# A change to a kernel

A Trainium2 kernel in Tile. Each change is traced through the code before it is run; then its result is given, and at the end why.

## The inputs

From the reference program:

~~~python
D_MODEL = 2048
BATCH = 1
SEQ = 256
DEPTH = 1
CHUNK = 64
EPS = 1e-6
A_HEAD_DIM = 64
A_WIDTH = D_MODEL // 2
A_HEADS = A_WIDTH // A_HEAD_DIM
A_LEFT_CHUNKS = 8
A_BAND = (A_LEFT_CHUNKS + 1) * CHUNK
MAX_REL = 128
N_REL = 2 * MAX_REL + 1
B_WIDTH = D_MODEL - A_WIDTH
B_GROUPS = 8
B_GROUP_DIM = B_WIDTH // B_GROUPS
B_BLOCK = 128
IN_WIDTH = 3 * A_WIDTH + 2 * B_WIDTH
D_FF = 5504
N_MOD = 9
kernel_name = "hybrid_chunk_attn_gmlp_macaron_block"
_first_inputs = setup_inputs
_narrow_inputs = setup_inputs
~~~

The reference program's inputs, by name, type and shape:

~~~text
x: float32 [1, 256, 2048]
c: float32 [1, 2048]
w_ada: float32 [1, 2048, 18432]
b_ada: float32 [1, 18432]
ffn1_pre_g: float32 [1, 2048]
ffn1_post_g: float32 [1, 2048]
ffn1_w_gu: float32 [1, 2048, 11008]
ffn1_w_down: float32 [1, 5504, 2048]
mix_pre_g: float32 [1, 2048]
mix_post_g: float32 [1, 2048]
w_in: float32 [1, 2048, 5120]
rel_bias: float32 [1, 16, 257]
ln_v_g: float32 [1, 1024]
ln_v_b: float32 [1, 1024]
w_s: float32 [1, 8, 128, 128]
b_s: float32 [1, 8, 128]
g_out_a: float32 [1, 1024]
g_out_b: float32 [1, 1024]
w_out: float32 [1, 2048, 2048]
ffn2_pre_g: float32 [1, 2048]
ffn2_post_g: float32 [1, 2048]
ffn2_w_gu: float32 [1, 2048, 11008]
ffn2_w_down: float32 [1, 5504, 2048]
~~~

## The kernel

This version passes the check below.

~~~python
import itertools
import math
from contextlib import ExitStack
import numpy as np
import concourse.bass as bass
import concourse.tile as tile
from concourse import mybir
from concourse.masks import make_identity
from concourse._compat import with_exitstack
F32 = mybir.dt.float32
F32R = mybir.dt.float32r
AF = mybir.ActivationFunctionType
ALU = mybir.AluOpType
AX = mybir.AxisListType
P = 128
D = 2048
KT = D // P
S = 256
NT = S // P
FF = 5504
AW = 1024
HD = 64
GROUPS = 8
EPS = 1e-6
CH = 512
CHUNKS = [(c, min(CH, FF - c)) for c in range(0, FF, CH)]
MAX_REL = 128
MASKED = -1e30
HUGE = 3.0e38
V_PRE = (0, 16, 32)
V_POST = (48, 64, 80)
V_GA, V_GB, V_BS = 96, 104, 112
V_N = 120
SH, SC, GT = (0, 3, 6), (1, 4, 7), (2, 5, 8)
class Lazy:
    def __init__(self, tc, stack, name, bufs, before=None):
        self.args, self.before, self.pool = (tc, stack, name, bufs), before, None
    def tile(self, *args, **kw):
        if self.pool is None:
            if self.before:
                self.before()
            tc, stack, name, bufs = self.args
            self.pool = stack.enter_context(tc.tile_pool(name=name, bufs=bufs))
        return self.pool.tile(*args, **kw)
@with_exitstack
def block_kernel(ctx: ExitStack, tc: tile.TileContext, a: dict, out: bass.AP):
    nc = tc.nc
    PSUM = bass.MemoryType.PSUM
    const = ctx.enter_context(tc.tile_pool(name="const", bufs=1))
    yp = ctx.enter_context(tc.tile_pool(name="yp", bufs=1))
    hp = ctx.enter_context(tc.tile_pool(name="hp", bufs=1))
    wraw = ctx.enter_context(tc.tile_pool(name="wraw", bufs=3))
    wsp = ctx.enter_context(tc.tile_pool(name="wsp", bufs=4))
    adap = ctx.enter_context(tc.tile_pool(name="adap", bufs=2))
    sm = ctx.enter_context(tc.tile_pool(name="sm", bufs=4))
    pmm = ctx.enter_context(tc.tile_pool(name="pmm", bufs=6, space=PSUM))
    ptr = ctx.enter_context(tc.tile_pool(name="ptr", bufs=2, space=PSUM))
    uid = [0]
    def nm(s):
        uid[0] += 1
        return f"{s}_{uid[0]}"
    dr = ctx.enter_context(tc.tile_pool(name="dr", bufs=1, space=bass.MemoryType.DRAM))
    x_dram = dr.tile([S, D], F32, tag="x1", name="x1")
    xp = ctx.enter_context(tc.tile_pool(name="xp", bufs=1))
    def load_x(src):
        res = [xp.tile([P, D], F32, tag=f"x{t}", name=nm(f"x{t}")) for t in range(NT)]
        for t in range(NT):
            nc.sync.dma_start(res[t], src[t * P:(t + 1) * P, :])
        return res
    x = load_x(a["x"])
    c_bc = const.tile([P, D], F32, tag="c_bc", name="c_bc")
    nc.sync.dma_start(c_bc, a["c"].partition_broadcast(P))
    vec = const.tile([P, V_N], F32, tag="vec", name="vec")
    nc.sync.dma_start(vec, a["vec"])
    bada = const.tile([P, 9 * KT], F32, tag="bada", name="bada")
    nc.sync.dma_start(bada, a["b_ada"])
    ident = const.tile([P, P], F32, tag="ident", name="ident")
    make_identity(nc, ident)
    mhalf = const.tile([P, 1], F32, tag="mhalf", name="mhalf")
    nc.gpsimd.memset(mhalf, -0.5)
    mod = const.tile([P, 9 * KT], F32, tag="mod", name="mod")
    gmul = const.tile([P, 3 * KT], F32, tag="gmul", name="gmul")
    warm = sm.tile([P, 1], F32, tag="r", name="warm", bufs=8)
    nc.scalar.activation(warm, mhalf, AF.Silu)
    def mm3(ps, st, mv, start, stop):
        (ah, al), (wh, wl) = st, mv
        nc.tensor.matmul(ps, ah, wh, start=start, stop=False)
        nc.tensor.matmul(ps, ah, wl, start=False, stop=False)
        nc.tensor.matmul(ps, al, wh, start=False, stop=stop)
    def load(src, off, n):
        raw = wraw.tile([P, 2048], F32, tag="raw", name=nm("raw"))
        nc.sync.dma_start(raw[:, :n], src[off:off + P * n].rearrange("(p n) -> p n", p=P))
        return raw
    order = {"ada": (None, 0), "split": []}
    def after(inst, first):
        tc.add_manual_dep(inst.ins, first.ins.name, mybir.DependencyInfo(
            mybir.DependencyClass.NoSync, mybir.DependencyReason.DATA), reason="order")
    slots = {"seq": itertools.repeat(wsp), "hold": None}
    def use_slots(*parts, once=()):
        flat = lambda ps: [p for p, n in ps for _ in range(n)]
        slots["seq"] = itertools.chain(flat(once), itertools.cycle(flat(parts)))
    def slot():
        pool = next(slots["seq"])
        if pool is adap:
            st = adap.tile([P, D], F32R, tag="ada", name=nm("adas"))
            return st[:, :1024], st[:, 1024:]
        return (pool.tile([P, 1024], F32R, tag="hi", name=nm("hi")),
                pool.tile([P, 1024], F32R, tag="lo", name=nm("lo")))
    def split(raw):
        n = raw.shape[1]
        hi, lo = slot()
        i_hi = nc.scalar.copy(hi[:, :n], raw)
        i_lo = nc.vector.tensor_tensor(lo[:, :n], raw, hi[:, :n].bitcast(F32), op=ALU.subtract)
        order["last"] = (i_hi, i_lo)
        if order["split"]:
            on_act, on_dve = order["split"].pop(0)
            after(i_hi, on_act)
            after(i_lo, on_dve)
        return hi, lo
    def new_sums(tag, n):
        sums = sm.tile([P, n + 1], F32, tag=tag, name=nm(tag), bufs=2)
        nc.gpsimd.memset(sums[:, n:n + 1], EPS)
        return sums
    def square(junk, v, sums, i, width):
        return nc.scalar.activation(junk, v, AF.Square, scale=width ** -0.5, accum_out=sums[:, i:i + 1])
    def rstd(sums):
        ms = sm.tile([P, 1], F32, tag="ms", name=nm("ms"))
        nc.vector.tensor_reduce(ms, sums, axis=AX.X, op=ALU.add)
        r = sm.tile([P, 1], F32, tag="r", name=nm("r"), bufs=8)
        nc.gpsimd.tensor_tensor(r, ms, mhalf, op=ALU.pow)
        return r
    ada_queue = [(m, k) for m in (GT[0], SC[1], SH[1], SC[2], SH[2], GT[1], GT[2]) for k in range(KT)]
    def ada_block(m, kt, spare=None):
        if spare:
            st = yp.tile([P, D], F32, tag=spare, name=nm("ada"))
        else:
            st = adap.tile([P, D], F32, tag="ada", name=nm("ada"))
        i = m * KT + kt
        nc.sync.dma_start(st, a["w_ada"][i * P:(i + 1) * P, :])
        inst = nc.vector.tensor_tensor_reduce(
            out=st, in0=st, in1=c_bc, scale=1.0, scalar=bada[:, i:i + 1],
            op0=ALU.mult, op1=ALU.add, accum_out=mod[:, i:i + 1],
        )
        last, n = order["ada"]
        if n:
            after(inst, last)
            order["ada"] = (last, n - 1)
    def gain(i, k0, k1):
        nc.vector.scalar_tensor_tensor(
            out=gmul[:, i * KT + k0:i * KT + k1], in0=mod[:, SC[i] * KT + k0:SC[i] * KT + k1],
            scalar=1.0, in1=vec[:, V_PRE[i] + k0:V_PRE[i] + k1], op0=ALU.add, op1=ALU.mult,
        )
    tick_acc = [0.0, 0.0]
    def tick():
        tick_acc[0] += tick_acc[1]
        while tick_acc[0] >= 1.0:
            tick_acc[0] -= 1.0
            if ada_queue:
                ada_block(*ada_queue.pop(0))
    def flush_ada(m):
        while (m, KT - 1) in ada_queue:
            ada_block(*ada_queue.pop(0))
    def gate(i, factor, gp):
        col = sm.tile([P, KT], F32, tag="gcol", name=nm("gcol"), bufs=1)
        nc.vector.scalar_tensor_tensor(
            out=col, in0=mod[:, GT[i] * KT:(GT[i] + 1) * KT], scalar=factor,
            in1=vec[:, V_POST[i]:V_POST[i] + KT], op0=ALU.mult, op1=ALU.mult,
        )
        ps = ptr.tile([KT, P], F32, tag="tr", name=nm("gps"))
        nc.tensor.transpose(ps, col, ident)
        row = sm.tile([KT, P], F32, tag="xn", name=nm("grow"), bufs=2)
        nc.scalar.copy(row, ps)
        gd = dr.tile([KT, P], F32, tag=f"gd{i}", name=nm("gd"))
        nc.sync.dma_start(gd, row)
        g = gp.tile([P, D], F32, tag="gate", name=nm("gate"))
        nc.sync.dma_start(g, gd[:, :].rearrange("k p -> (k p)").partition_broadcast(P))
        return g
    def new_h():
        return (hp.tile([P, KT, S], F32R, tag="hhi", name=nm("hhi")),
                hp.tile([P, KT, S], F32R, tag="hlo", name=nm("hlo")))
    def split_act(h32, hi, lo):
        i_hi = nc.scalar.copy(hi, h32)
        return i_hi, nc.vector.tensor_tensor(lo, h32, hi.bitcast(F32), op=ALU.subtract)
    def pre(i, x, t, ssq, h):
        hi, lo = h
        r = rstd(ssq)
        ts = slice(t * P, (t + 1) * P)
        dg = sm.tile([P, P], F32, tag="xn", name=nm("dg"), bufs=2)
        nc.vector.tensor_scalar(dg, ident, r, None, op0=ALU.mult)
        for j in range(4):
            ps = ptr.tile([P, 4, P], F32, tag="tr", name=nm("xtp"))
            for q in range(4):
                nc.tensor.matmul(ps[:, q, :], x[t][:, (4 * j + q) * P:(4 * j + q + 1) * P], dg, start=True, stop=True)
            h32 = sm.tile([P, 4, P], F32, tag="h32", name=nm("h32"), bufs=2)
            for q in range(4):
                kt = 4 * j + q
                g1 = gmul[:, i * KT + kt:i * KT + kt + 1]
                s1 = mod[:, SH[i] * KT + kt:SH[i] * KT + kt + 1]
                if q:
                    nc.scalar.activation(h32[:, q, :], ps[:, q, :], AF.Identity, bias=s1, scale=g1)
                else:
                    nc.vector.tensor_scalar(h32[:, q, :], ps[:, q, :], g1, s1, op0=ALU.mult, op1=ALU.add)
            inst = split_act(h32, hi[:, 4 * j:4 * j + 4, ts], lo[:, 4 * j:4 * j + 4, ts])
            if t == 0:
                order["split"] += [inst] * 2
        order["ada"] = (inst[1], 2)
    def y_done(t, n, y, ysq, g, junk, behind=None):
        ns = slice(n * CH, (n + 1) * CH)
        inst = square(junk, y[t][:, ns], ysq[t], n, D)
        if behind:
            after(inst, behind[0])
        r = rstd(ysq[t]) if n == 3 else None
        nc.vector.tensor_tensor(y[t][:, ns], y[t][:, ns], g[:, ns], op=ALU.mult)
        return r
    def new_ysq():
        return [new_sums("ysq", 4) for _ in range(NT)]
    def post(x, t, y, r):
        xsq = new_sums("xsq", 4)
        for j in range(4):
            js = slice(j * CH, (j + 1) * CH)
            i_x = nc.vector.scalar_tensor_tensor(out=x[t][:, js], in0=y[t][:, js], scalar=r, in1=x[t][:, js], op0=ALU.mult, op1=ALU.add)
            junk = sm.tile([P, CH], F32, tag="xn", name=nm("junk"), bufs=2)
            i_sq = square(junk, x[t][:, js], xsq, j, D)
        if t == 0:
            order["split"] += [(i_sq, i_x)] * 2
        return xsq
    LEAD = 8
    def ffn(wgu, wdn, h, avp, ahp, plan, rate, gate_of, finish, lead=(), after_lead=(), ahead=None):
        hi, lo = h
        C = len(CHUNKS)
        ps_of, acc, act_of, stat = {}, {}, {}, {}
        def hst(kt, t):
            return hi[:, kt, t * P:(t + 1) * P], lo[:, kt, t * P:(t + 1) * P]
        def banks(n_tr=0):
            res = [pmm.tile([P, CH], F32, tag="mm", name=nm("gu")) for _ in range(4 - n_tr)]
            res += [ptr.tile([P, CH], F32, tag="tr", name=nm("gu")) for _ in range(n_tr)]
            return [[res[2 * b + t] for t in range(NT)] for b in range(2)]
        def gu_load(c, p):
            off, w = CHUNKS[c]
            return load(wgu, 2 * D * off + p * P * 4 * w, 4 * w)
        def visit(c, p, start, stop, bank_outer=False, raw=None):
            w = CHUNKS[c][1]
            raw = raw or gu_load(c, p)
            tick()
            sp = [split(raw[:, 2 * q * w:2 * (q + 1) * w]) for q in range(2)]
            todo = [(q, b, t) for q in range(2) for b in range(2) for t in range(NT)]
            if bank_outer:
                todo.sort(key=lambda v: (v[1], v[2], v[0]))
            for q, b, t in todo:
                mv = (sp[q][0][:, b * w:(b + 1) * w], sp[q][1][:, b * w:(b + 1) * w])
                mm3(ps_of[c][b][t][:, :w], hst(2 * p + q, t), mv, start and q == 0, stop and q == 1)
        def lead_chunk(c, sp):
            w = CHUNKS[c][1]
            ps_of[c] = banks()
            sp = list(sp)
            def mm(kt, t):
                for b in range(2):
                    mv = (sp[kt][0][:, b * w:(b + 1) * w], sp[kt][1][:, b * w:(b + 1) * w])
                    mm3(ps_of[c][b][t][:, :w], hst(kt, t), mv, kt == 0, kt == KT - 1)
            for kt in range(KT + LEAD):
                if kt < KT and kt >= len(sp):
                    raw = gu_load(c, kt // 2)
                    sp += [split(raw[:, 2 * q * w:2 * (q + 1) * w]) for q in range(2)]
                if kt < KT:
                    mm(kt, 0)
                if kt >= LEAD:
                    mm(kt - LEAD, 1)
        def spill(c):
            if c not in acc:
                if c >= 4:
                    tl = yp.tile([P, D], F32, tag=f"y{c - 4}", name=nm("acc"))
                    acc[c] = [[tl[:, (2 * b + t) * CH:(2 * b + t + 1) * CH] for t in range(NT)] for b in range(2)]
                else:
                    pr = (slots["hold"].tile([P, 1024], F32, tag="hi", name=nm("acc")),
                          slots["hold"].tile([P, 1024], F32, tag="lo", name=nm("acc")))
                    acc[c] = [[pr[b][:, t * CH:(t + 1) * CH] for t in range(NT)] for b in range(2)]
                for b in range(2):
                    for t in range(NT):
                        nc.scalar.copy(acc[c][b][t], ps_of[c][b][t])
            else:
                for b in range(2):
                    for t in range(NT):
                        nc.vector.tensor_tensor(acc[c][b][t], acc[c][b][t], ps_of[c][b][t], op=ALU.add)
            del ps_of[c]
        def act(c):
            w = CHUNKS[c][1]
            res = []
            for t in range(NT):
                gu = [ps_of[c][b][t][:, :w] for b in range(2)]
                if c in acc:
                    for b in range(2):
                        nc.vector.tensor_tensor(acc[c][b][t], acc[c][b][t], gu[b], op=ALU.add)
                    gu = [acc[c][b][t] for b in range(2)]
                av = avp.tile([P, CH], F32, tag="av", name=nm("av"), bufs=2)
                nc.scalar.activation(av[:, :w], gu[0], AF.Silu)
                nc.vector.tensor_tensor(av[:, :w], av[:, :w], gu[1], op=ALU.mult)
                res.append(av)
            act_of[c] = res
            del ps_of[c]
        def trans(c):
            nk = CHUNKS[c][1] // P
            stat[c] = []
            for t in range(NT):
                av = act_of[c][t]
                ps = ptr.tile([P, 4, P], F32, tag="tr", name=nm("atp"))
                for q in range(nk):
                    nc.tensor.transpose(ps[:, q, :], av[:, q * P:(q + 1) * P], ident)
                if c == C - 1:
                    ah, al = (sm.tile([P, 4, P], F32R, tag="h32" if t else "xn", name=nm("aw"), bufs=2) for _ in range(2))
                else:
                    ah = ahp.tile([P, 4, P], F32R, tag=f"ah{t}", name=nm("ah"), bufs=2)
                    al = ahp.tile([P, 4, P], F32R, tag=f"al{t}", name=nm("al"), bufs=2)
                nc.scalar.copy(ah[:, :nk, :], ps[:, :nk, :])
                nc.vector.tensor_tensor(al[:, :nk, :], ps[:, :nk, :], ah[:, :nk, :].bitcast(F32), op=ALU.subtract)
                stat[c].append((ah, al))
        y = []
        def down(cs):
            fresh = not y
            if fresh:
                y.extend(yp.tile([P, D], F32, tag=f"y{t}", name=nm(f"y{t}")) for t in range(NT))
            for n in range(4):
                ns = slice(n * CH, (n + 1) * CH)
                ps = [pmm.tile([P, CH], F32, tag="mm", name=nm("dn")) for _ in range(NT)]
                for c in cs:
                    off, w = CHUNKS[c]
                    nk = w // P
                    raw = load(wdn, D * off + n * P * nk * CH, nk * CH)
                    tick()
                    for k0 in range(0, nk, 2):
                        wh, wl = split(raw[:, k0 * CH:(k0 + 2) * CH])
                        for t in range(NT):
                            for k in range(k0, k0 + 2):
                                s = slice((k - k0) * CH, (k - k0 + 1) * CH)
                                st = (stat[c][t][0][:, k, :], stat[c][t][1][:, k, :])
                                mm3(ps[t], st, (wh[:, s], wl[:, s]), c == cs[0] and k == 0, c == cs[-1] and k == nk - 1)
                for t in range(NT):
                    if fresh:
                        nc.scalar.copy(y[t][:, ns], ps[t])
                    else:
                        nc.vector.tensor_tensor(y[t][:, ns], y[t][:, ns], ps[t], op=ALU.add)
        def down_last(c, g):
            off, w = CHUNKS[c]
            nk = w // P
            ysq = new_ysq()
            blocks = []
            tail = ahead is None
            for i in range(nk):
                raw = load(wdn, D * off + i * P * 2048, 2048)
                tick()
                for q in range(2):
                    wh, wl = split(raw[:, q * 1024:(q + 1) * 1024])
                    blocks += [(wh[:, :CH], wl[:, :CH]), (wh[:, CH:], wl[:, CH:])]
            if not tail:
                ahead()
            def mm(t, n):
                ps = pmm.tile([P, CH], F32, tag="mm", name=nm("dn"))
                for k in range(nk):
                    mm3(ps, (stat[c][t][0][:, k, :], stat[c][t][1][:, k, :]), blocks[n * nk + k], k == 0, k == nk - 1)
                return ps
            def evac(t, n, ps):
                ns = slice(n * CH, (n + 1) * CH)
                nc.vector.tensor_tensor(y[t][:, ns], y[t][:, ns], ps, op=ALU.add)
                return y_done(t, n, y, ysq, g, avp.tile([P, CH], F32, tag="av", name=nm("junk"), bufs=2))
            with tc.high_priority():
                for n in range(4):
                    r = evac(0, n, mm(0, n))
                late = [mm(1, n) for n in range(4)]
                if not tail:
                    finish(0, y, r)
                for n in range(4):
                    r1 = evac(1, n, late[n])
                if tail:
                    finish(0, y, r)
                finish(1, y, r1)
        todo, ready = [], []
        if plan:
            kts, credit = 0, 0.0
            held = plan[0][0]
            first(0)
            raw = gu_load(*plan[0])
            kts = 1
            for v, (c, p) in enumerate(plan):
                while kts < 2 * p + 2:
                    first(kts)
                    kts += 1
                fresh = c not in ps_of
                if fresh:
                    for o in [o for o in ps_of if o != held]:
                        spill(o)
                    ps_of[c] = banks(0 if c == held else 2)
                rest = plan[v + 1:]
                nxt = [d for d, _ in rest if d != held]
                stop = c not in [d for d, _ in rest] or (c != held and nxt and nxt[0] != c)
                visit(c, p, fresh, bool(stop), bank_outer=v > 0, raw=raw)
                raw = None
                credit += 0.2
                while credit >= 1.0:
                    credit -= 1.0
                    if kts < KT:
                        first(kts)
                        kts += 1
                if p == KT // 2 - 1:
                    if ready:
                        trans(ready[-1])
                    act(c)
                    ready.append(c)
            for o in list(ps_of):
                spill(o)
            todo = [c for c in sorted(acc, reverse=True) if c not in ready]
            started = todo + ready
            todo += [c for c in range(C) if c not in started]
        else:
            todo = list(range(C))
        tick_acc[1] = rate if plan else 0.0
        for c in todo:
            if plan and c not in acc and slots["hold"] is not None:
                use_slots((wsp, 4), (slots["hold"], 3))
                slots["hold"] = None
            p0 = max(p for d, p in plan if d == c) + 1 if c in acc else 0
            pm, pe = (p0 + KT // 2) // 2, KT // 2
            if lead and c == 0:
                lead_chunk(0, lead)
                use_slots(*after_lead)
                p0 = pe
            else:
                ps_of[c] = banks()
            for p in range(p0, pe):
                if p == pm:
                    for r in ready:
                        if r not in stat:
                            trans(r)
                visit(c, p, p == p0, p == pe - 1)
            act(c)
            tick_acc[1] = rate
            if c == C - 1:
                g = gate_of()
                tick_acc[1] = 0.0
            if len(ready) == 2:
                down(ready)
                ready = []
            ready.append(c)
        trans(C - 1)
        down_last(C - 1, g)
    h = new_h()
    pts = []
    xsq = [new_sums("xsq", 1) for _ in range(NT)]
    for t in range(NT):
        junk = yp.tile([P, D], F32, tag="y0", name=nm("junk"))
        square(junk, x[t], xsq[t], 0, D)
    nc.scalar.activation(c_bc, c_bc, AF.Silu)
    for t in range(NT):
        r = rstd(xsq[t])
        for j in range(4):
            xn = sm.tile([P, CH], F32, tag="xn", name=nm("xn"), bufs=2)
            nc.vector.tensor_scalar(xn, x[t][:, j * CH:(j + 1) * CH], r, None, op0=ALU.mult)
            if len(pts) < 6:
                ps = pmm.tile([P, 4, P], F32, tag="mm", name=nm("xtp"))
            else:
                ps = ptr.tile([P, 4, P], F32, tag="tr", name=nm("xtp"))
            for q in range(4):
                nc.tensor.transpose(ps[:, q, :], xn[:, q * P:(q + 1) * P], ident)
            pts.append(ps)
    xnT = [xp.tile([P, 8, S], F32, tag=f"x{i}", name=nm("xnT")) for i in range(2)]
    for j in range(4):
        for t in range(NT):
            dst = xnT[j // 2][:, 4 * (j % 2):4 * (j % 2) + 4, t * P:(t + 1) * P]
            if t:
                nc.scalar.copy(dst, pts[4 * t + j])
            else:
                nc.vector.tensor_copy(dst, pts[4 * t + j])
    def first(kt):
        ada_block(SC[0], kt, "y0" if kt == 1 else None)
        ada_block(SH[0], kt, "y1" if kt == 1 else None)
        gain(0, kt, kt + 1)
        h32 = sm.tile([P, S], F32, tag="h32", name=nm("h32"), bufs=2)
        nc.scalar.activation(h32, xnT[kt // 8][:, kt % 8, :], AF.Identity,
                             bias=mod[:, SH[0] * KT + kt:SH[0] * KT + kt + 1], scale=gmul[:, kt:kt + 1])
        split_act(h32, h[0][:, kt, :], h[1][:, kt, :])
    win_off = [0]
    def in_visit():
        raw = load(a["w_in"], win_off[0], 2048)
        win_off[0] += P * 2048
        tick()
        return [split(raw[:, 1024 * q:1024 * (q + 1)]) for q in range(2)]
    PLAN = []
    turn = [4, 5, 3, 2, 1]
    for ps_ in ((0,), (1, 2), (3, 4), (5,)):
        first_two = [(c, p) for p in ps_ for c in ((turn[0], 0) if PLAN else (0, turn[0]))]
        PLAN += first_two + [(c, p) for c in turn[1:] for p in ps_]
        turn = turn[::-1]
    PLAN += [(c, p) for p in (6, 7) for c in (4, 0)]
    wx = ExitStack()
    wx1 = slots["hold"] = wx.enter_context(tc.tile_pool(name="wx1", bufs=3))
    h2, x1, sp1 = [], [], []
    if True:
        avp = wx.enter_context(tc.tile_pool(name="av1", bufs=2))
        gp = wx.enter_context(tc.tile_pool(name="gp1", bufs=1))
        ahs = ExitStack()
        ahp = Lazy(tc, ahs, "ah1", 2)
        def ahead1():
            ahs.close()
            pre = wx.enter_context(tc.tile_pool(name="pre1", bufs=2))
            rest = ((adap, 2), (pre, 2), (wsp, 4), (wx1, 3))
            use_slots(*rest, once=((wx1, 1),) + rest)
            for _ in range(3):
                sp1.extend(in_visit())
        def gate1():
            flush_ada(SH[1])
            gain(1, 0, KT)
            x1.extend(load_x(a["x"]))
            return gate(0, 0.5, gp)
        def finish1(t, y, r):
            if not h2:
                h2.extend(new_h())
            pre(1, x1, t, post(x1, t, y, r), h2)
            nc.sync.dma_start(x_dram[t * P:(t + 1) * P, :], x1[t])
        ffn(a["w_gu1"], a["w_dn1"], h, avp, ahp, PLAN, 0.7, gate1, finish1, ahead=ahead1)
    h = h2
    tick_acc[1] = 0.0
    bt = vec[:, V_BS:V_BS + GROUPS]
    def in_pair(between=(), sp=(), lag=0):
        between = list(between)
        ps = [[pmm.tile([P, CH], F32, tag="mm", name=nm("pj")) for _ in range(NT)] for _ in range(2)]
        sp = list(sp)
        def mm(kt, t, b):
            ts = slice(t * P, (t + 1) * P)
            mv = (sp[kt][0][:, b * CH:(b + 1) * CH], sp[kt][1][:, b * CH:(b + 1) * CH])
            mm3(ps[b][t], (h[0][:, kt, ts], h[1][:, kt, ts]), mv, kt == 0, kt == KT - 1)
        for kt in range(KT + lag):
            if kt < KT and kt >= len(sp):
                sp += in_visit()
            for b in range(2):
                if kt < KT:
                    mm(kt, 0, b)
                if kt >= lag:
                    mm(kt - lag, 1, b)
            if between and kt % 2:
                between.pop(0)()
        return ps
    def merge(rows, m, vcol, t, j):
        ts = slice(t * P, (t + 1) * P)
        tp = ptr.tile([P, 4, P], F32, tag="tr", name=nm("mt"))
        for q in range(4):
            nc.tensor.transpose(tp[:, q, :], rows[:, (4 * j + q) * P:(4 * j + q + 1) * P], ident)
        h32 = sm.tile([P, 4, P], F32, tag="h32", name=nm("h32"), bufs=2)
        nc.vector.tensor_tensor(h32, tp, vec[:, vcol + 4 * j:vcol + 4 * j + 4].unsqueeze(2).to_broadcast([P, 4, P]), op=ALU.mult)
        split_act(h32, m[0][:, 4 * j:4 * j + 4, ts], m[1][:, 4 * j:4 * j + 4, ts])
    pa = in_pair(sp=sp1, lag=LEAD)
    tick_acc[1] = 0.9
    use_slots((wsp, 1))
    wx.close()
    oa = yp.tile([P, NT, AW], F32, tag="y0", name="oa")
    vr = yp.tile([P, 2, NT, CH], F32, tag="y1", name="vr")
    uv = [xp.tile([P, 2, AW], F32, tag=f"x{t}", name=nm("uv")) for t in range(NT)]
    with tc.tile_pool(name="at", bufs=1) as at:
        kz = [at.tile([P, 4, 2, S], F32R, tag=f"kz{i}", name=f"kz{i}") for i in range(2)]
        for i in range(2):
            nc.gpsimd.memset(kz[i][64:128, :, 0, :].bitcast(F32), 0.0)
            nc.gpsimd.memset(kz[i][0:64, :, 1, :].bitcast(F32), 0.0)
        def load_bias(h0):
            bias = at.tile([P, 2, S], F32, tag="bias", name=nm("bias"), bufs=2)
            nc.sync.dma_start(bias, a["rel"][:, h0:h0 + 2, :])
            nc.gpsimd.memset(bias[0:64, :, S - 64:S], MASKED)
            return bias
        def qk_rows(ps, which, t, qt):
            row = at.tile([P, CH], F32, tag="row", name=nm("row"), bufs=2)
            ts = slice(t * P, (t + 1) * P)
            if which == 0:
                nc.scalar.mul(row, ps, 1.0 / math.sqrt(HD))
            else:
                nc.scalar.copy(row, ps)
            tp = ptr.tile([P, 4, P], F32, tag="tr", name=nm("qkt"))
            for q in range(4):
                nc.tensor.transpose(tp[:, q, :], row[:, q * P:(q + 1) * P], ident)
            if which == 0:
                nc.scalar.copy(qt[0][:, :, ts], tp)
                nc.vector.tensor_tensor(qt[1][:, :, ts], tp, qt[0][:, :, ts].bitcast(F32), op=ALU.subtract)
            else:
                for j in range(2):
                    ps_ = slice(64 * j, 64 * j + 64)
                    nc.scalar.copy(kz[0][ps_, :, j, ts], tp[ps_])
                    nc.vector.tensor_tensor(kz[1][ps_, :, j, ts], tp[ps_], kz[0][ps_, :, j, ts].bitcast(F32), op=ALU.subtract)
        def qk(ps):
            qt = [at.tile([P, 4, S], F32R, tag=f"qt{i}", name=nm("qt")) for i in range(2)]
            for which in range(2):
                for t in range(NT):
                    qk_rows(ps[which][t], which, t, qt)
            return qt
        biases = {}
        def attend(gi, qt, pr, t):
            if t == 0:
                biases[pr] = load_bias(gi * 8 + 2 * pr)
            bias = biases[pr]
            nk = P * (t + 1)
            nb = t + 1
            ts = slice(t * P, (t + 1) * P)
            sp = pmm.tile([P, 2, S], F32, tag="mm", name=nm("sp"))
            mm3(sp[:, :, :nk], (qt[0][:, pr, ts], qt[1][:, pr, ts]),
                (kz[0][:, pr, :, :nk], kz[1][:, pr, :, :nk]), True, True)
            sb = at.tile([P, 2, S], F32, tag="sb", name=nm("sb"), bufs=3)
            mx = sm.tile([P, 2], F32, tag="mx", name=nm("mx"))
            sumx = sm.tile([P, 2], F32, tag="sumx", name=nm("sumx"))
            for j in range(2):
                nc.vector.tensor_tensor_reduce(
                    out=sb[:, j, :nk], in0=sp[:, j, :nk], in1=bias[:, j, S - nk:S],
                    scale=-1.0, scalar=HUGE, op0=ALU.add, op1=ALU.min, accum_out=mx[:, j:j + 1],
                )
                nc.scalar.activation(sb[:, j, :nk], sb[:, j, :nk], AF.Exp, bias=mx[:, j:j + 1], scale=-1.0,
                                     accum_out=sumx[:, j:j + 1])
            rs = sm.tile([P, 2], F32, tag="rs", name=nm("rs"))
            nc.vector.reciprocal(rs, sumx)
            pt = ptr.tile([P, 4, P], F32, tag="tr", name=nm("pt"))
            for j in range(2):
                for b in range(nb):
                    nc.tensor.transpose(pt[:, j * nb + b, :], sb[:, j, b * P:(b + 1) * P], ident)
            pts = at.tile([P, 4, P], F32, tag="pts", name=nm("pts"), bufs=2)
            nc.scalar.copy(pts[:, :2 * nb, :], pt[:, :2 * nb, :])
            po = ptr.tile([P, 2, HD], F32, tag="tr", name=nm("po"))
            for j in range(2):
                hc = (2 * pr + j) * HD
                for b in range(nb):
                    nc.tensor.matmul(po[:, j, :], pts[:, j * nb + b, :], vr[:, gi, b, hc:hc + HD],
                                     start=b == 0, stop=b == nb - 1)
            for j in range(2):
                hc = gi * CH + (2 * pr + j) * HD
                nc.vector.tensor_scalar(oa[:, t, hc:hc + HD], po[:, j, :], rs[:, j:j + 1], None, op0=ALU.mult)
        def units(gi, qt):
            return [lambda pr=pr, t=t: attend(gi, qt, pr, t) for pr in range(4) for t in range(NT)]
        qt = qk(pa)
        pb = in_pair()
        for i in range(2):
            for t in range(NT):
                nc.scalar.copy(vr[:, i, t, :], pb[i][t])
        pa = in_pair(units(0, qt))
        qt = qk(pa)
        pb = in_pair(units(1, qt))
    mxs = ExitStack()
    mbp = mxs.enter_context(tc.tile_pool(name="mb", bufs=1))
    m_b = [mbp.tile([P, 8, S], F32R, tag=f"m{i}", name=f"mb{i}") for i in range(2)]
    with tc.tile_pool(name="bp", bufs=1) as bp:
        lng = bp.tile([P, AW], F32, tag="lng", name="lng")
        nc.sync.dma_start(lng, a["ln_v_g"].partition_broadcast(P))
        lnb = bp.tile([P, AW], F32, tag="lnb", name="lnb")
        nc.sync.dma_start(lnb, a["ln_v_b"].partition_broadcast(P))
        wst = bp.tile([P, GROUPS, P], F32, tag="wst", name="wst")
        nc.sync.dma_start(wst, a["w_s"])
        nc.gpsimd.memset(wst[64:128, :, 0:64], 0.0)
        m_a = [bp.tile([P, 8, S], F32R, tag=f"m{i}", name=f"ma{i}") for i in range(2)]
        def norm_v(t):
            v = uv[t][:, 1, :]
            st = sm.tile([P, 2, 6], F32, tag="bst", name=nm("bst"), bufs=2)
            for b in range(2):
                nc.vector.bn_stats(st[:, b, :], v[:, b * CH:(b + 1) * CH])
            mv = sm.tile([P, 2], F32, tag="bmv", name=nm("bmv"), bufs=2)
            nc.vector.bn_aggr(mv, st)
            ve = sm.tile([P, 1], F32, tag="ms", name=nm("ve"))
            nc.vector.tensor_scalar(ve, mv[:, 1:2], EPS, None, op0=ALU.add)
            r = sm.tile([P, 1], F32, tag="r", name=nm("r"), bufs=8)
            nc.gpsimd.tensor_tensor(r, ve, mhalf, op=ALU.pow)
            nc.vector.tensor_scalar(v, v, mv[:, 0:1], r, op0=ALU.subtract, op1=ALU.mult)
            nc.vector.tensor_tensor(v, v, lng, op=ALU.mult)
            nc.vector.tensor_tensor(v, v, lnb, op=ALU.add)
        for t in range(NT):
            for b in range(2):
                nc.scalar.activation(uv[t][:, 1, b * CH:(b + 1) * CH], pb[b][t], AF.Gelu)
        ra, rb = [None] * NT, [None] * NT
        def norm_a(t):
            sq = new_sums("asq", 2)
            for j in range(2):
                junk = sm.tile([P, CH], F32, tag="xn", name=nm("junk"), bufs=2)
                square(junk, oa[:, t, j * CH:(j + 1) * CH], sq, j, AW)
            ra[t] = rstd(sq)
        def merge_a(t, j):
            merge(oa[:, t, :], m_a, V_GA, t, j)
        pu = in_pair([lambda: merge_a(0, 0), lambda: merge_a(0, 1), lambda: merge_a(1, 0), lambda: merge_a(1, 1),
                      lambda: norm_v(0), lambda: norm_v(1), lambda: norm_a(0), lambda: norm_a(1)])
        for t in range(NT):
            for b in range(2):
                nc.scalar.activation(uv[t][:, 0, b * CH:(b + 1) * CH], pu[b][t], AF.Gelu)
        y = [yp.tile([P, D], F32, tag=f"y{t}", name=nm(f"y{t}")) for t in range(NT)]
        def gating(t, j):
            u, v = uv[t][:, 0, :], uv[t][:, 1, :]
            zp = ptr.tile([P, 4, P], F32, tag="tr", name=nm("zp"))
            for q in range(4):
                gi = 4 * j + q
                nc.tensor.matmul(zp[:, q, :], wst[:, gi, :], v[:, gi * P:(gi + 1) * P], start=True, stop=True)
            for q in range(4):
                gi = 4 * j + q
                us = u[:, gi * P:(gi + 1) * P]
                nc.vector.scalar_tensor_tensor(out=us, in0=zp[:, q, :], scalar=bt[:, gi:gi + 1], in1=us, op0=ALU.add, op1=ALU.mult)
        def norm_b(t):
            sq = new_sums("bsq", 1)
            square(uv[t][:, 1, :], uv[t][:, 0, :], sq, 0, AW)
            rb[t] = rstd(sq)
        def merge_b(t, j):
            merge(uv[t][:, 0, :], m_b, V_GB, t, j)
        wo_off = [0]
        def wo_visit():
            raw = load(a["w_out"], wo_off[0], 2048)
            wo_off[0] += P * 2048
            tick()
            return [split(raw[:, 1024 * q:1024 * (q + 1)]) for q in range(2)]
        def wo_mm(ps, m, sp, kt, t):
            for b in range(2):
                mv = (sp[0][:, b * CH:(b + 1) * CH], sp[1][:, b * CH:(b + 1) * CH])
                ts = slice(t * P, (t + 1) * P)
                mm3(ps[b][t], (m[0][:, kt, ts], m[1][:, kt, ts]), mv, kt == 0, kt == 7)
        def wo_banks():
            return [[pmm.tile([P, CH], F32, tag="mm", name=nm("wo")) for _ in range(NT)] for _ in range(2)]
        def out_pair(m, between=()):
            between = list(between)
            ps = wo_banks()
            for kt in range(0, 8, 2):
                sp = wo_visit()
                for q in range(2):
                    for t in range(NT):
                        wo_mm(ps, m, sp[q], kt + q, t)
                for _ in range(2):
                    if between:
                        between.pop(0)()
            return ps
        todo_b = [lambda t=t, j=j: gating(t, j) for t in range(NT) for j in range(2)]
        todo_m = [lambda t=t, j=j: merge_b(t, j) for t in range(NT) for j in range(2)]
        for n2 in range(2):
            ps = out_pair(m_a, (todo_b + todo_m, [lambda: norm_b(0), lambda: norm_b(1)])[n2])
            for t in range(NT):
                for b in range(2):
                    n = 2 * n2 + b
                    nc.scalar.mul(y[t][:, n * CH:(n + 1) * CH], ps[b][t], ra[t])
    x2, h3 = [], []
    wx2 = mxs.enter_context(tc.tile_pool(name="wx2", bufs=3))
    with tc.tile_pool(name="gp2", bufs=1) as gp:
        ysq = new_ysq()
        def evac_b(t, n, ps, behind=None):
            ns = slice(n * CH, (n + 1) * CH)
            inst = nc.vector.scalar_tensor_tensor(out=y[t][:, ns], in0=ps, scalar=rb[t], in1=y[t][:, ns], op0=ALU.mult, op1=ALU.add)
            if behind:
                after(inst, behind[1])
            return y_done(t, n, y, ysq, g, sm.tile([P, CH], F32, tag="xn", name=nm("junk"), bufs=2), behind)
        use_slots((wsp, 4), (wx2, 3))
        tick_acc[1] = 1.5
        ps = out_pair(m_b)
        flush_ada(GT[1])
        tick_acc[1] = 0.0
        gain(2, 0, KT)
        g = gate(1, 1.0, gp)
        use_slots((adap, 1), once=((wsp, 3), (wx2, 3), (wsp, 1)))
        sp = wo_visit() + wo_visit()
        for t in range(NT):
            for b in range(2):
                evac_b(t, b, ps[b][t], order["last"])
        x2.extend(load_x(x_dram))
        ps = wo_banks()
        for kt in range(8):
            if kt >= len(sp):
                sp += wo_visit()
            wo_mm(ps, m_b, sp[kt], kt, 0)
        use_slots((wsp, 1), once=((adap, 1), (wsp, 4)))
        sp3 = []
        for p in range(3):
            raw = load(a["w_gu2"], p * P * 2048, 2048)
            sp3.append((raw, [split(raw[:, 1024 * q:1024 * (q + 1)]) for q in range(2 if p < 2 else 1)]))
        for kt in range(8):
            wo_mm(ps, m_b, sp[kt], kt, 1)
        h3.extend(new_h())
        with tc.high_priority():
            for t in range(NT):
                for b in range(2):
                    r = evac_b(t, 2 + b, ps[b][t])
                pre(2, x2, t, post(x2, t, y, r), h3)
    mxs.close()
    wx3 = ctx.enter_context(tc.tile_pool(name="wx3", bufs=3))
    with ExitStack() as ahs:
        avp = ahs.enter_context(tc.tile_pool(name="av2", bufs=2))
        gp = ahs.enter_context(tc.tile_pool(name="gp3", bufs=1))
        prs = ExitStack()
        pre3 = prs.enter_context(tc.tile_pool(name="pre3", bufs=2))
        ahp = Lazy(tc, ahs, "ah2", 2, prs.close)
        use_slots((wx3, 3), (pre3, 2), (adap, 2), (wsp, 4))
        raw = sp3[2][0]
        lead = [sl for _, sls in sp3 for sl in sls] + [split(raw[:, 1024:])]
        def gate3():
            flush_ada(GT[2])
            return gate(2, 0.5, gp)
        def finish3(t, y, r):
            for j in range(4):
                js = slice(j * CH, (j + 1) * CH)
                nc.vector.scalar_tensor_tensor(out=x2[t][:, js], in0=y[t][:, js], scalar=r, in1=x2[t][:, js], op0=ALU.mult, op1=ALU.add)
                nc.sync.dma_start(out[t * P:(t + 1) * P, js], x2[t][:, js])
        ffn(a["w_gu2"], a["w_dn2"], h3, avp, ahp, None, 0.15, gate3, finish3, lead=lead,
            after_lead=((wx3, 3), (wsp, 4)))
def _flat(units):
    return np.concatenate([np.ascontiguousarray(u).reshape(-1) for u in units])
def _gu(w):
    g, u = w[:, :FF].reshape(KT, P, FF), w[:, FF:].reshape(KT, P, FF)
    units = []
    for c, n in CHUNKS:
        for k in range(0, KT, 2):
            units.append(np.stack([v[k + q, :, c:c + n] for q in range(2) for v in (g, u)], axis=1))
    return _flat(units)
def _down(w):
    units = []
    for c, n in CHUNKS:
        blk = w[c:c + n].reshape(n // P, P, 4, CH)
        if c != CHUNKS[-1][0]:
            units += [blk[:, :, j, :].transpose(1, 0, 2) for j in range(4)]
    seq = [blk[k, :, j, :] for j in range(4) for k in range(n // P)]
    units += [np.stack(seq[i:i + 4], axis=1) for i in range(0, len(seq), 4)]
    return _flat(units)
def _pairs(w, ks, pairs):
    v = w.reshape(-1, P, w.shape[1] // CH, CH)
    return [np.stack([v[k + q, :, c, :] for q in range(2) for c in pr], axis=1)
            for pr in pairs for k in range(ks[0], ks[1], 2)]
def _cols(v):
    return np.asarray(v).reshape(-1, P).T
def kernel(**inputs):
    import concourse.bacc as _bacc
    import concourse.tile as _tile
    from concourse import mybir as _mybir
    from concourse.bass_utils import run_bass_kernel_spmd as _run
    w = {k: np.asarray(v) for k, v in inputs.items()}
    dist = np.clip(P + np.arange(P)[:, None] - np.arange(S)[None, :], -MAX_REL, MAX_REL) + MAX_REL
    arrays = {
        "x": w["x"][0],
        "c": w["c"][0],
        "w_ada": w["w_ada"][0].T,
        "b_ada": _cols(w["b_ada"][0]),
        "vec": np.concatenate([_cols(w[k][0]) for k in (
            "ffn1_pre_g", "mix_pre_g", "ffn2_pre_g", "ffn1_post_g", "mix_post_g", "ffn2_post_g",
            "g_out_a", "g_out_b", "b_s")], axis=1),
        "w_gu1": _gu(w["ffn1_w_gu"][0]),
        "w_dn1": _down(w["ffn1_w_down"][0]),
        "w_in": _flat(_pairs(w["w_in"][0], (0, KT), ((0, 2), (4, 5), (1, 3), (8, 9), (6, 7)))),
        "rel": w["rel_bias"][0][:, dist].transpose(1, 0, 2),
        "ln_v_g": w["ln_v_g"][0],
        "ln_v_b": w["ln_v_b"][0],
        "w_s": w["w_s"][0].transpose(2, 0, 1),
        "w_out": _flat(_pairs(w["w_out"][0], (0, 8), ((0, 1), (2, 3))) + _pairs(w["w_out"][0], (8, 16), ((0, 1), (2, 3)))),
        "w_gu2": _gu(w["ffn2_w_gu"][0]),
        "w_dn2": _down(w["ffn2_w_down"][0]),
    }
    nc = _bacc.Bacc("TRN2", target_bir_lowering=False, num_devices=1)
    feeds, args = {}, {}
    for name, v in arrays.items():
        v = np.ascontiguousarray(v)
        feeds[f"in_{name}_dram"] = v
        args[name] = nc.dram_tensor(f"in_{name}_dram", v.shape, _mybir.dt.from_np(v.dtype), kind="ExternalInput").ap()
    out = nc.dram_tensor("out_0_dram", (S, D), _mybir.dt.float32, kind="ExternalOutput").ap()
    with _tile.TileContext(nc) as tc:
        block_kernel(tc, args, out)
    r = _run(nc, [feeds], core_ids=[0])
    return r.results[0]["out_0_dram"].reshape(1, S, D)
~~~

## The check

Each version is built for the chip and then run in the instruction-level simulator with its race detector on. The run must end, and the outputs must be finite and agree with the reference within bounds. A version can fail by a data race, a semaphore race, a deadlock, NaN or inf, wrong values, a read of memory that it has not written, or a refusal by the build. The simulator fills memory that was never written with NaN and refuses most reads of bytes that still belong to an earlier tile. Tile gives a tile its slot at its first write; tiles of one tag take their slots in the order in which the code first writes them, while other ready work may be reordered; a deadlock over slots is found when the kernel is built.

## Change 1, to the kernel above

~~~diff
--- before.py
+++ after.py
@@ -166,14 +166,11 @@
             out=col, in0=mod[:, GT[i] * KT:(GT[i] + 1) * KT], scalar=factor,
             in1=vec[:, V_POST[i]:V_POST[i] + KT], op0=ALU.mult, op1=ALU.mult,
         )
-        ps = ptr.tile([KT, P], F32, tag="tr", name=nm("gps"))
-        nc.tensor.transpose(ps, col, ident)
-        row = sm.tile([KT, P], F32, tag="xn", name=nm("grow"), bufs=2)
-        nc.scalar.copy(row, ps)
         gd = dr.tile([KT, P], F32, tag=f"gd{i}", name=nm("gd"))
-        nc.sync.dma_start(gd, row)
+        with nc.allow_non_contiguous_dma(reason="2048 numbers"):
+            nc.gpsimd.dma_start(gd[:, :].rearrange("k p -> p k"), col)
         g = gp.tile([P, D], F32, tag="gate", name=nm("gate"))
-        nc.sync.dma_start(g, gd[:, :].rearrange("k p -> (k p)").partition_broadcast(P))
+        nc.gpsimd.dma_start(g, gd[:, :].rearrange("k p -> (k p)").partition_broadcast(P))
         return g
     def new_h():
         return (hp.tile([P, KT, S], F32R, tag="hhi", name=nm("hhi")),
~~~

### Trace

1. There is one hunk, in `gate`.
 - The `ps` tile (pool `ptr`, tag `tr`), the PE transpose of `col`, the `row` tile (`sm`, tag `xn`) and its ScalarE copy are removed.
 - The store to `gd` (DRAM, `[16,128]`, tag `gd{i}`) now reads `col` `[128,16]` directly, through `gd[:, :].rearrange("k p -> p k")`, from the gpsimd queue.
 - The broadcast load of `g` `[128,2048]` moves from sync to gpsimd.

2. Shapes and indices. `col` is written by `scalar_tensor_tensor` as `[P, KT]` = `[128,16]`. The rearranged destination is `[128,16]` with steps 1 and 128, so `col[p,k]` goes to flat position 128k+p.
 - First: p=0, k=0 goes to 0. Middle: p=5, k=7 goes to 901. Last: p=127, k=15 goes to 2047.
 - The removed path made `ps[k,p] = col[p,k]` and stored row k at 128k, the same position. Every one of the 2048 positions is named once, so the rule against repeated destinations holds.
 - `k p -> (k p)` then gives feature 128k+p in column order. `mod` and `vec` hold feature 128k+p at partition p, column k (`_cols` reshapes to (-1,128) and transposes). The values agree.

3. Is the operand legal for a gpsimd DMA? Both sides are F32, so no cast; the source is SBUF and the destination DRAM. On the SBUF side, partitions come from dim 0 and the later dim runs inside the 16-element row. The destination's last step is 128 elements, which is strided. The Trainium skill's DMA page says that this lowers to one descriptor per element: slow, not illegal. The line `with nc.allow_non_contiguous_dma(...)` announces it to the builder; that helper's definition is not printed.

4. Does the descriptor count overflow something? The store has 2048 elements. With outermost sizes 128 and 128, k is 16 engines, so 128 per engine plus completion. The 65,535 limit applies to SP and ACT queues. For the Pool queue the limit is the 16 KiB per partition carveout. 128 per engine plus completion fits. The load reads 8 KiB rows over 128 partitions, a smaller number of descriptors.

5. Is the load ordered behind the store? Both now go out on one gpsimd queue, and the skill says that two DMAs on a queue are not ordered for read after write; only the completion semaphore orders them. `gd` comes from `dr.tile`, a Tile DRAM tile, written by the first call and read by the second over the same 2048 elements. Tile records the read-after-write and places the wait for the DMA's completion. The order rests on that tracking rather than on the queue, so the shared queue takes nothing away.

6. Who keeps `col` alive? Tag `gcol` has `bufs=1`, and `gate` runs three times: `gate1`, the mixer's `gate(1, 1.0, gp)` and `gate3`. The second `col` takes its slot at its first DVE write, after the release of the first, which depends on all accessors, now the store instead of the transpose. The three `gd` tags are `gd0`, `gd1` and `gd2`.

7. Can the gpsimd queue block in a cycle? The other `nc.gpsimd` calls in the kernel are memsets and the `pow` in `rstd` and `norm_v`. The store waits on `col`, which needs `mod[:, GT]`: ada loads on sync and DVE reductions.
 - In `gate1`, `gp1` is a pool of its own with one `gate` tile; the `new_ysq` memsets and later `pow`s come behind it, and no input of `col` needs them.
 - In the mixer, the `gp2` space may wait for earlier pools' readers. The `pow` of `norm_b` that feeds `rb` is written before, in `out_pair(m_a, ...)`.
 - `gate3` uses `gp3` alike. No wait leads back.

8. Do the removed allocations upset the order of the slots? `tr` loses one tile and `xn` loses one, each a complete write-read-release of its own. The tiles of a tag take their slots in the order of their first writes, and no code indexes slots by parity. The `xn` tag stays at 2048 bytes per buffer from `junk` and `xn`, so no pool grows. Fewer claims cannot add a slot cycle here.

9. Short elements: the skill notes that transfers under 512 B do a read-modify-write. It states this as a line-rate matter, and does not say that adjacent 4-byte writes lose data in one DMA. Contention of DVE's 2-port modes with software descriptor generation delays the store but changes no bytes.

10. Weighing: the indices match, and the operands are legal by the printed rules. The riskiest new access is the read of `gd` behind a scattered store on the same queue, closed by `gd = dr.tile(...)`, which Tile tracks. The remaining doubt is a builder rule on the element-wise store. The forecast is a pass.

Verdict before the run: it passes the check (chance of passing: 88 in 100).

### Result

The version passed the check.

## Why change 1 passed

A near version was refused by the build:

~~~text
ValueError: I-5149 (InstTensorCopy): ins[0], tensor 'gps_969_5146', is in PSUM, which the Pool engine (nc.gpsimd) cannot read or write, and the compiler refuses it. Issue this instruction on nc.vector or nc.scalar, or give it a tensor in SBUF
  line 517, in block_kernel: ffn(a["w_gu1"], a["w_dn1"], h, avp, ahp, PLAN, 0.7, gate1, finish1, ahead=ahead1)
  line 436, in ffn: g = gate_of()
  line 511, in gate1: return gate(0, 0.5, gp)
  line 172, in gate: nc.gpsimd.tensor_copy(row, ps)
~~~

From that version to this one:

~~~diff
--- before.py
+++ after.py
@@ -167,10 +167,7 @@
             in1=vec[:, V_POST[i]:V_POST[i] + KT], op0=ALU.mult, op1=ALU.mult,
         )
-        ps = ptr.tile([KT, P], F32, tag="tr", name=nm("gps"))
-        nc.tensor.transpose(ps, col, ident)
-        row = sm.tile([KT, P], F32, tag="xn", name=nm("grow"), bufs=2)
-        nc.gpsimd.tensor_copy(row, ps)
         gd = dr.tile([KT, P], F32, tag=f"gd{i}", name=nm("gd"))
-        nc.gpsimd.dma_start(gd, row)
+        with nc.allow_non_contiguous_dma(reason="2048 numbers"):
+            nc.gpsimd.dma_start(gd[:, :].rearrange("k p -> p k"), col)
         g = gp.tile([P, D], F32, tag="gate", name=nm("gate"))
         nc.gpsimd.dma_start(g, gd[:, :].rearrange("k p -> (k p)").partition_broadcast(P))
~~~

The place most easily broken is the operand of the moved instruction. Once the gate's evacuation goes to the Pool engine, its source must not be in PSUM. In this version the store reads `col`, which is `sm.tile([P, KT], F32, tag="gcol", ...)` in SBUF, through `nc.gpsimd.dma_start(gd[:, :].rearrange("k p -> p k"), col)`. No PSUM tile remains in `gate`.

The near version kept `ps = ptr.tile([KT, P], ...)` and copied it with `nc.gpsimd.tensor_copy(row, ps)`. The build refused that copy: I-5149 has `gps_969_5146` in PSUM, "which the Pool engine (nc.gpsimd) cannot read or write". The rule stands in the message and in the Trainium skill's PSUM page. In the kernel before the change, `nc.scalar.copy(row, ps)` kept it, since ScalarE may read PSUM.

The rearrangement does what the removed transpose did: `col[p,k]` goes to 128k+p, each of 2048 positions once, and the `k p -> (k p)` load reads them in that order. The store and the load share a queue, which by the skill's DMA page does not order a read behind a write; `gd` is a Tile tile, so Tile makes the load wait for the store. The simulator's pass does not settle the scattered 4-byte writes on a chip (not run).

The trace in hindsight. The forecast was right. Steps 1 and 3 decided it: step 1 has `ps` and its copy removed, which is what separates this version from the refused one, and step 3 finds for the store that takes their place that "the source is SBUF and the destination DRAM". Steps 2 and 5 close the layout and the read after write. Recounted: 128 × 16 = 2048 elements, 128 per engine over 16, and position 128·7+5 = 901.

The doubt over a builder rule on the element-wise store is settled: the build took it. Step 3 rested on `allow_non_contiguous_dma`, whose body is not printed. The effect of 4-byte writes on a chip stays open. No second fault was named.

To carry over. When a PSUM evacuation is moved to gpsimd or replaced by a DMA, check that the new source is an SBUF tile, then map element by element that the rearranged store gives the layout the removed transpose gave.
